# A change to a kernel

A Trainium2 kernel in raw Bass. Each change is traced through the code before it is run; then its result is given, and at the end why.

## The inputs

From the reference program:

~~~python
D_MODEL = 1024
BATCH = 1
SEQ = 512
DEPTH = 2
CHUNK = 64
Q_BLOCK = 128
N_HEADS = 8
QK_NOPE_DIM = 128
QK_ROPE_DIM = 64
V_HEAD_DIM = 128
Q_LORA_RANK = 512
KV_LORA_RANK = 256
ROPE_THETA = 10000.0
MAX_POS_OFFSET = 16384
CONV_WIDTH = 3
D_FF = ((8 * D_MODEL // 3 + 255) // 256) * 256
RMS_EPS = 1e-6
N_MLA_LAYERS = (DEPTH + 1) // 2
N_CONV_LAYERS = DEPTH // 2
MLA_IN_DIM = Q_LORA_RANK + KV_LORA_RANK + QK_ROPE_DIM
kernel_name = "hybrid_mla_shortconv_swiglu_trunk"
_drawn_inputs = setup_inputs
def setup_inputs(seed: int = 0) -> dict:
    key = jax.random.key(seed)
    ks = jax.random.split(key, 24)
    def w(k, shape, fan_in):
        return jax.random.normal(k, shape, jnp.float32) * (fan_in ** -0.5)
    def gain(k, shape):
        return 1.0 + 0.05 * jax.random.normal(k, shape, jnp.float32)
    x = jax.random.normal(ks[0], (BATCH, SEQ, D_MODEL), jnp.float32)
    offset = jax.random.randint(ks[1], (BATCH, 1), 0, MAX_POS_OFFSET, dtype=jnp.int32)
    positions = (offset + jnp.arange(SEQ, dtype=jnp.int32)[None, :]).astype(jnp.int32)
    L_a, L_b = N_MLA_LAYERS, N_CONV_LAYERS
    return {
        "x": x,
        "positions": positions,
        "mla_norm": gain(ks[2], (L_a, D_MODEL)),
        "mla_w_in": w(ks[3], (L_a, D_MODEL, MLA_IN_DIM), D_MODEL),
        "mla_g_cq": gain(ks[4], (L_a, Q_LORA_RANK)),
        "mla_g_ckv": gain(ks[5], (L_a, KV_LORA_RANK)),
        "mla_w_uq": w(ks[6], (L_a, Q_LORA_RANK, N_HEADS * (QK_NOPE_DIM + QK_ROPE_DIM)), Q_LORA_RANK),
        "mla_w_ukv": w(ks[7], (L_a, KV_LORA_RANK, N_HEADS * (QK_NOPE_DIM + V_HEAD_DIM)), KV_LORA_RANK),
        "mla_w_o": w(ks[8], (L_a, N_HEADS * V_HEAD_DIM, D_MODEL), N_HEADS * V_HEAD_DIM),
        "conv_norm": gain(ks[9], (L_b, D_MODEL)),
        "conv_w_in": w(ks[10], (L_b, D_MODEL, 3 * D_MODEL), D_MODEL),
        "conv_w": w(ks[11], (L_b, CONV_WIDTH, D_MODEL), CONV_WIDTH),
        "conv_w_out": w(ks[12], (L_b, D_MODEL, D_MODEL), D_MODEL),
        "ffn_norm": gain(ks[13], (DEPTH, D_MODEL)),
        "ffn_w_gate": w(ks[14], (DEPTH, D_MODEL, D_FF), D_MODEL),
        "ffn_w_up": w(ks[15], (DEPTH, D_MODEL, D_FF), D_MODEL),
        "ffn_w_down": w(ks[16], (DEPTH, D_FF, D_MODEL), D_FF),
        "final_norm": gain(ks[17], (D_MODEL,)),
    }
def setup_inputs(seed=0):
    import zlib
    import numpy as np
    out = dict(_drawn_inputs(seed))
    spreads = {}
    factors = {'mla_norm': 3.256,
     'mla_g_cq': 5.611,
     'mla_g_ckv': 3.639,
     'ffn_norm': 3.196,
     'conv_norm': 4.398}
    for name, (base, spread) in spreads.items():
        noise = np.random.default_rng([zlib.crc32(name.encode()), seed]).standard_normal(out[name].shape)
        drawn = base * np.exp(spread * noise) if base else spread * noise
        out[name] = __import__('jax').numpy.asarray(drawn.astype(out[name].dtype))
    for name, factor in factors.items():
        out[name] = (out[name] * factor).astype(out[name].dtype)
    return out
~~~

## The kernel

This version passes the check below. Parts that the changes do not touch are left out, as marked.

~~~python
from collections import Counter
from contextlib import ExitStack, contextmanager
import math
import numpy as np
import concourse.bass as bass
from concourse import mybir
F32 = mybir.dt.float32
F32R = mybir.dt.float32r
I32 = mybir.dt.int32
ALU = mybir.AluOpType
ACT = mybir.ActivationFunctionType
AX_X = mybir.AxisListType.X
ds = bass.ds
P = 128
SEQ = 512
TOK = SEQ // P
D = 1024
KD = D // P
HEADS, NOPE, ROPE, VDIM = 8, 128, 64, 128
QRANK, KVRANK = 512, 256
KQ, KKV = QRANK // P, KVRANK // P
D_FF = (8 * D // 3 + 255) // 256 * 256
KF = D_FF // P
CONV = 3
EPS = 1e-6
SCALE = 1.0 / math.sqrt(NOPE + ROPE)
HALF = ROPE // 2
SLOT = KD * 2 * P
PAIRS = HEADS // 2
DOWN_K = [range(0, 8), range(8, 16), range(16, KF)]
UQ_N = KQ * 2 * (NOPE + ROPE)
UKV_N = KKV * 2 * (NOPE + VDIM)
KR_N = KD * 2 * ROPE
DOWN_N = [len(ks) * 2 * P for ks in DOWN_K]
DOWN_AHEAD = (DOWN_N * 3)[2:8]
VEC_ROWS = [("mla_norm", KD), ("mla_g_cq", KQ), ("mla_g_ckv", KKV), ("ffn_norm0", KD), ("conv_norm", KD),
            ("ffn_norm1", KD), ("final_norm", KD), ("conv_w", CONV * KD)]
VEC = {}
for _name, _rows in VEC_ROWS:
    VEC[_name] = sum(r for _, r in VEC_ROWS[:len(VEC)])
N_VEC = sum(r for _, r in VEC_ROWS)
FREQ, SIGN, HALF_PI, HEAD_MASK = N_VEC, N_VEC + 1, N_VEC + 2, N_VEC + 3
N_COLS = N_VEC + 5
PT_STEP = 3 * P
QN, QR = 0, 2 * SEQ
KN = QR + SEQ
VV = KN + 2 * SEQ
PT = [VV + TOK * 2 * VDIM, VV + TOK * 2 * VDIM + TOK * PT_STEP + P]
OO = PT[1] + TOK * PT_STEP + P
CKV = OO + (HEADS - KKV) * SEQ
MASK_Q = OO + HEADS * SEQ
MASK_K = MASK_Q + P
assert MASK_K + P <= KF * SEQ
PI_BELOW = 3.1415925
ROUND = 1.5 * 2.0 ** 23
MASKED = -float(2.0 ** 93)
Q_BANKS, K_BANKS, V_BANKS, TURNED, HEAD_BANKS = (4, 5, 6), (1, 2), (4, 5), (7, 0), (3, 7)
W_O_BANKS, DOWN_BANKS, CONV_OUT_BANKS = ((4, 5), (1, 2)), ((4, 5), (6, 7)), ((0, 1), (2, 3))
ROUND_USES = dict(b0=6, b1=3, b2=3, b3=3, b4=2, b5=2, b6=1, b7=5)
PROB = [[h * 1280 + x for x in (0, 128, 384, 768)] for h in range(2)]
def two_pi_parts():
    rest, parts = 2 * math.pi, []
    for _ in range(2):
        exponent = math.floor(math.log2(rest))
        unit = 2.0 ** (exponent - 11)
        parts.append(math.floor(rest / unit) * unit)
        rest -= parts[-1]
    return parts + [rest]
class Tally:
    def __init__(self):
        self.base, self.here, self.per, self.i = Counter(), Counter(), {}, None
    def add(self, name, k=1):
        self.here[name] += k
        return self.now(name)
    def now(self, name):
        n = self.base[name] + self.here[name]
        per = self.per.get(name, 0)
        return n if self.i is None or not per else self.i * per + n
    @contextmanager
    def loop(self, engine, rounds, **per):
        self.base, self.here = self.base + self.here, Counter()
        with engine.Fori(0, rounds) as i:
            self.per, self.i = per, i
            yield i
            assert dict(+self.here) == per, (dict(self.here), per)
        self.base += Counter({k: v * rounds for k, v in per.items()})
        self.here, self.per, self.i = Counter(), {}, None
def wait(engine, semaphore, count):
    if not (isinstance(count, int) and count == 0):
        engine.wait_ge(semaphore, count)
def turned_view(t, h, qi):
    c0 = PT[h] + qi * P
    return t[:, c0:c0 + TOK * PT_STEP].rearrange("p (j c) -> p j c", j=TOK)[:, 0:qi + 1, 0:P]
def build(nc, xt, positions, vectors, weights_in, out):
    with ExitStack() as ctx:
        def sb(name, cols, dt=F32):
            return ctx.enter_context(nc.sbuf_tensor(name, [P, cols], dt))
        def sem(name):
            return ctx.enter_context(nc.semaphore(name))
        xT = sb("xT", KD * SEQ)
        a_hi, a_lo = sb("a_hi", KD * SEQ, F32R), sb("a_lo", KD * SEQ, F32R)
        mid_hi, mid_lo = sb("mid_hi", KF * SEQ, F32R), sb("mid_lo", KF * SEQ, F32R)
# ... lines 103 to 105 left out
        work = sb("work", 6 * SEQ)
# ... lines 107 to 110 left out
        ident, ones = sb("ident", P), sb("ones", P)
        vec = sb("vec", N_COLS)
        row_max, exp_bias, row_sum, row_inv = (sb(n, 8) for n in ("row_max", "exp_bias", "row_sum", "row_inv"))
# ... lines 114 to 116 left out
        bank = [ctx.enter_context(nc.psum_tensor(f"bank{b}", [P, SEQ], F32)) for b in range(8)]
        A, MID = (a_hi, a_lo), (mid_hi, mid_lo)
        LATENT = tuple(t[:, CKV:CKV + KKV * SEQ] for t in MID)
        HEAD_OUT = tuple(t[:, OO:OO + HEADS * SEQ] for t in MID)
        def tile(t, m, n=SEQ):
            return t[:, m * SEQ:m * SEQ + n]
        x_squares = [tile(work, m) for m in range(6)] + [sq[:, :], rstd[:, :]]
        def tap(t, m):
            return vec[:, VEC["conv_w"] + t * KD + m:VEC["conv_w"] + t * KD + m + 1]
        def turned_bank(qi):
            return bank[TURNED[qi % 2]][:, 0:(qi + 1) * P].rearrange("p (j c) -> p j c", c=P)
        x_loaded = [sem(f"x_loaded{j}") for j in range(KD // 2)]
# ... lines 129 to 132 left out
        w_split = [sem(f"w_split{s}") for s in range(2)]
        chunk_done = [sem(f"chunk_done{s}") for s in range(2)]
        drained = [sem(f"drained{b}") for b in range(8)]
        operand_ready = sem("operand_ready")
# ... lines 137 to 147 left out
        angles_ready, trig_done = sem("angles_ready"), sem("trig_done")
        masks_made, ones_made, ident_made = sem("masks_made"), sem("ones_made"), sem("ident_made")
        keys_done = sem("keys_done")
        rope_ready = sem("rope_ready")
        scores_done = sem("scores_done")
        max_ready = sem("max_ready")
        probs_ready = sem("probs_ready")
        probs_turned = sem("probs_turned")
        head_done = sem("head_done")
        y_ready = sem("y_ready")
        out_stored = sem("out_stored")
        step = sem("step")
        own = sem("own")
        block = ctx.enter_context(nc.Block())
        @block.sync
        def _(sp):
            T = Tally()
            def load_x(j):
                sp.dma_start(xT[:, 2 * j * SEQ:2 * (j + 1) * SEQ].rearrange("p (t s) -> p t s", t=2),
                             xt[2 * j * P:2 * (j + 1) * P, :].rearrange("(t p) s -> p t s", p=P)).then_inc(x_loaded[j], 16)
            def load(s, c, n=SLOT):
                wait(sp, w_split[s], T.add(f"slot{s}") - 1)
                sp.dma_start(raw[s][:, 0:n].rearrange("p (o n) -> p o n", o=1),
                             weights_in[ds(c, 1), :, 0:n].rearrange("o p n -> p o n")).then_inc(raw_loaded[s], 16)
            def loads(c0, rounds, sizes):
                per = len(sizes)
                with T.loop(sp, rounds, slot0=per // 2, slot1=per // 2) as i:
                    for k, n in enumerate(sizes):
                        load(k % 2, i * per + (c0 + k), n)
                return c0 + rounds * per
# ... lines 178 to 202 left out
            def do(instruction):
                instruction.then_inc(own, 1)
                n[0] += 1
                pool.wait_ge(own, n[0])
# ... lines 207 to 217 left out
        def _(pe):
            T = Tally()
            def open_bank(b):
                wait(pe, drained[b], T.add(f"b{b}") - 1)
            def taken(b):
                pe.wait_ge(drained[b], T.now(f"b{b}"))
            def product(o, lhs, rhs, start, stop):
                pe.matmul(o, lhs[0], rhs[0], start=start, stop=False, skip_group_check=True)
                pe.matmul(o, lhs[0], rhs[1], start=False, stop=False, skip_group_check=True)
                return pe.matmul(o, lhs[1], rhs[0], start=False, stop=stop, skip_group_check=True)
            def slot(s, c0):
                return w_hi[s][:, c0:c0 + P], w_lo[s][:, c0:c0 + P]
            def operand(buf, k):
                return tile(buf[0], k), tile(buf[1], k)
            def chunk(s, banks, buf, ks=range(KD), first=True, last=True, ready=None, n0=0):
                pe.wait_ge(w_split[s], T.add(f"slot{s}"))
                if first:
                    for b in banks:
                        open_bank(b)
                k_tiles(s, banks, buf, ks, first, last, ready, n0).then_inc(chunk_done[s], 1)
            def k_tiles(s, banks, buf, ks, first, last, ready=None, n0=0):
                for n, k in enumerate(ks):
                    if ready is not None:
                        pe.wait_ge(operand_ready, ready + k + 1)
                    for m, b in enumerate(banks):
                        mm = product(bank[b][:, :], slot(s, ((n0 + n) * len(banks) + m) * P), operand(buf, k),
                                     first and n == 0, last and n == len(ks) - 1)
                return mm
            def stat(b, tiles):
                if tiles:
                    pe.wait_ge(squares_added, T.add("squares", tiles))
                open_bank(b)
                pe.matmul(bank[b][:, :], ones[:, :], acc[:, :], start=True, stop=True).then_inc(stat_summed, 1)
            def token_stat(b, tiles):
                pe.wait_ge(squares_added, T.add("squares", tiles))
                open_bank(b)
                for j in range(TOK):
                    mm = pe.matmul(bank[b][:, j:j + 1], acc[:, j * P:(j + 1) * P], ones[:, 0:1], start=True, stop=True)
                mm.then_inc(stat_summed, 1)
            pe.wait_ge(ones_made, 1)
            pe.wait_ge(half_split, 1)
# ... lines 259 to 263 left out
            stat(7, 0)
            chunk(1, [2, 3], A)
            stat(6, KKV)
            chunk(0, [4, 5], A)
            chunk(1, [0], A)
            made = KD
            def keys(s):
                for h, b in enumerate(K_BANKS):
                    open_bank(b)
                    for k in range(KKV):
                        mm = product(bank[b][:, :], slot(s, (k * 4 + h) * P), operand(LATENT, k), k == 0, k == KKV - 1)
                mm.then_inc(keys_done, 1)
            def values(s):
                for j in range(TOK):
                    b = V_BANKS[j // 2]
                    if j % 2 == 0:
                        open_bank(b)
                    for k in range(KKV):
                        c = tuple(t[:, k * SEQ + j * P:k * SEQ + (j + 1) * P] for t in LATENT)
                        wv = tuple(t[:, (k * 4 + 2) * P:(k * 4 + 4) * P] for t in (w_hi[s], w_lo[s]))
                        mm = product(bank[b][:, j % 2 * 2 * VDIM:(j % 2 + 1) * 2 * VDIM], c, wv, k == 0, k == KKV - 1)
                mm.then_inc(chunk_done[s], 1)
            def scores():
                queries = [T.now("b4") - 1, T.now("b5") - 1]
                pe.wait_ge(rope_ready, T.add("rope"))
                for h in range(2):
                    pe.wait_ge(drained[Q_BANKS[h]], queries[h])
                    if h == 0:
                        taken(K_BANKS[0])
                        taken(K_BANKS[1])
                    for qi in range(TOK):
                        L = (qi + 1) * P
                        open_bank(qi)
                        o = bank[qi][:, 0:L]
                        qn = tuple(t[:, QN + h * SEQ + qi * P:QN + h * SEQ + (qi + 1) * P] for t in MID)
                        qr = tuple(t[:, QR + qi * P:QR + (qi + 1) * P] for t in MID)
                        product(o, qn, tuple(t[:, KN + h * SEQ:KN + h * SEQ + L] for t in MID), True, False)
                        product(o, qr, tuple(tile(t, KQ + KKV + h, L) for t in A), False, False)
                        pe.matmul(bank[qi][:, L - P:L], mid_hi[:, MASK_Q:MASK_Q + P], mid_hi[:, MASK_K:MASK_K + P],
                                  start=False, stop=True, skip_group_check=True).then_inc(scores_done, 1)
            def turn():
                turned = []
                for h in range(2):
                    for qi in range(TOK):
                        pe.wait_ge(probs_ready, T.add("probs"))
                        b = TURNED[qi % 2]
                        open_bank(b)
                        for j in range(qi + 1):
                            p0 = PROB[h][qi] + j * P
                            tr = pe.transpose(bank[b][:, j * P:(j + 1) * P], work[:, p0:p0 + P], ident[:, :])
                        tr.then_inc(probs_turned, 1)
                    turned.append([(b, T.now(f"b{b}")) for b in TURNED])
                return turned
            def heads(turned, values_taken):
                for b, n in values_taken:
                    pe.wait_ge(drained[b], n)
                for h, o in enumerate(HEAD_BANKS):
                    for b, n in turned[h]:
                        pe.wait_ge(drained[b], n)
                    open_bank(o)
                    for j in range(TOK):
                        v0, p0, n = VV + (j * 2 + h) * VDIM, PT[h] + j * SEQ, SEQ - j * P
                        mm = product(bank[o][:, j * P:], tuple(t[:, v0:v0 + VDIM] for t in MID),
                                     tuple(t[:, p0:p0 + n] for t in MID), j == 0, j == TOK - 1)
                    mm.then_inc(head_done, 1)
            pe.wait_ge(w_split[0], T.add("slot0"))
            pe.wait_ge(operand_ready, made + KKV)
            made += KKV
            keys(0)
            token_stat(6, KQ)
            chunk(1, Q_BANKS, A, range(KQ), ready=made)
            values(0)
            pe.wait_ge(operand_ready, made + KQ + 1)
            made += KQ + 1
            pe.wait_ge(masks_made, 1)
            pe.wait_ge(ident_made, 1)
            with T.loop(pe, PAIRS - 1, slot0=1, slot1=1, rope=1, probs=8, **ROUND_USES):
                values_taken = [(b, T.now(f"b{b}")) for b in V_BANKS]
                scores()
                chunk(0, Q_BANKS, A, range(KQ))
                turned = turn()
                pe.wait_ge(w_split[1], T.add("slot1"))
                keys(1)
                heads(turned, values_taken)
                values(1)
            values_taken = [(b, T.now(f"b{b}")) for b in V_BANKS]
            scores()
            last_two = range(HEADS - 2, HEADS)
            pe.wait_ge(w_split[0], T.add("slot0"))
            for b in W_O_BANKS[0]:
                open_bank(b)
            k_tiles(0, W_O_BANKS[0], HEAD_OUT, range(HEADS - 2), True, False)
            heads(turn(), values_taken)
            pe.wait_ge(w_split[1], T.add("slot1"))
            for b in W_O_BANKS[1]:
                open_bank(b)
            k_tiles(1, W_O_BANKS[1], HEAD_OUT, range(HEADS - 2), True, False)
            for b in HEAD_BANKS:
                taken(b)
            for s in range(2):
                k_tiles(s, W_O_BANKS[s], HEAD_OUT, last_two, False, True, n0=HEADS - 2).then_inc(chunk_done[s], 1)
            for s in range(2):
                chunk(s, W_O_BANKS[s], HEAD_OUT)
            def two_pairs(buf, ready=None):
                with T.loop(pe, 2, slot0=1, slot1=1, b0=1, b1=1, b2=1, b3=1):
                    chunk(0, [0, 1], buf, ready=ready)
                    chunk(1, [2, 3], buf)
            def ffn(made):
                chunk(0, [0, 1], A, ready=made)
                stat(4, KD)
# ... lines 374 to 395 left out
            open_bank(1)
            pe.matmul(bank[1][:, :], ones[:, :], work[:, 0:SEQ], start=True, stop=True).then_inc(rms_spread, 1)
        @block.scalar
        def _(act):
            T = Tally()
            def split(s, n=SLOT):
                k = T.add(f"slot{s}")
                act.wait_ge(raw_loaded[s], k * 16)
                wait(act, chunk_done[s], k - 1)
                act.activation(w_hi[s][:, 0:n], raw[s][:, 0:n], ACT.Copy).then_inc(hi_split[s], 1)
            def rms(b, width):
                act.wait_ge(stat_summed, T.add("stat"))
                act.activation(bank[b][:, :], bank[b][:, :], ACT.Sqrt, bias=eps[:, 0:1], scale=1.0 / width).then_inc(rms_done, 1)
            def token_rms_of(b, width):
                act.wait_ge(stat_summed, T.add("stat"))
                act.activation(token_rms[:, :], bank[b][:, 0:TOK], ACT.Sqrt, bias=eps[:, 0:1], scale=1.0 / width).then_inc(drained[b], 1)
            def take(dst, src):
                act.activation(dst, src, ACT.Copy).then_inc(hi_taken, 1)
            def square(src, dst, ring):
                wait(act, squares_added, max(0, T.add("squares") - ring))
                act.activation(dst, src, ACT.Square).then_inc(squared, 1)
            def banks_used(uses):
                for b, n in uses.items():
                    T.add(b, n)
            def square_drained(b, src, dst, ring):
                act.wait_ge(drained[b], T.add(f"b{b}"))
                square(src, dst, ring)
            def square_x(j):
                act.wait_ge(x_loaded[j], 16)
                for m in (2 * j, 2 * j + 1):
                    act.activation(x_squares[m], tile(xT, m), ACT.Square).then_inc(x_squared, 1)
            act.wait_ge(half_loaded, 16)
            act.activation(w_hi[0][:, 0:SLOT // 2], raw[0][:, 0:SLOT // 2], ACT.Copy).then_inc(half_hi, 1)
            square_x(0)
            T.add("slot0")
            act.wait_ge(raw_loaded[0], 16)
            act.activation(w_hi[0][:, SLOT // 2:], raw[0][:, SLOT // 2:], ACT.Copy).then_inc(hi_split[0], 1)
            for j in range(1, KD // 2):
                square_x(j)
# ... lines 435 to 449 left out
            act.wait_ge(angles_ready, 1)
            act.activation(sin[:, :], cos[:, :], ACT.Sin, scale=vec[:, SIGN:SIGN + 1]).then_inc(trig_done, 1)
            act.activation(cos[:, :], cos[:, :], ACT.Abs).then_inc(trig_done, 1)
            act.wait_ge(trig_done, 2)
            act.activation(cos[:, :], cos[:, :], ACT.Sin, bias=vec[:, HALF_PI:HALF_PI + 1], scale=-1.0).then_inc(trig_done, 1)
            def keys():
                act.wait_ge(keys_done, T.add("keys"))
                for h, b in enumerate(K_BANKS):
                    take(tile(mid_hi[:, KN:], h), bank[b][:, :])
            def queries(s):
                act.wait_ge(chunk_done[s], T.now(f"slot{s}"))
                for h in range(2):
                    take(tile(mid_hi[:, QN:], h), bank[Q_BANKS[h]][:, :])
            def values(s):
                act.wait_ge(chunk_done[s], T.now(f"slot{s}"))
                for h, b in enumerate(V_BANKS):
                    take(tile(mid_hi[:, VV:], h), bank[b][:, :])
            def exps(h):
                for qi in range(TOK):
                    act.wait_ge(max_ready, T.add("max"))
                    k, L = h * TOK + qi, (qi + 1) * P
                    act.activation(work[:, PROB[h][qi]:PROB[h][qi] + L], bank[qi][:, 0:L], ACT.Exp, bias=exp_bias[:, k:k + 1],
                                   scale=query_scale[:, qi:qi + 1], accum_out=row_sum[:, k:k + 1]).then_inc(drained[qi], 1)
            def turned():
                for h in range(2):
                    for qi in range(TOK):
                        act.wait_ge(probs_turned, T.add("turned"))
                        take(turned_view(mid_hi, h, qi), turned_bank(qi))
            keys()
            token_rms_of(6, QRANK)
            queries(1)
            values(0)
            banks_used(dict(b1=1, b2=1, b4=2, b5=2, b6=2))
            with T.loop(act, PAIRS - 1, slot0=1, slot1=1, keys=1, max=8, turned=8, **ROUND_USES):
                exps(0)
                split(0, UQ_N)
                exps(1)
                split(1, UKV_N)
                queries(0)
                turned()
                keys()
                values(1)
                banks_used(ROUND_USES)
            exps(0)
            split(0)
            exps(1)
            split(1)
            turned()
            banks_used(dict(b0=6, b1=2, b2=2, b3=3, b7=5))
            def residuals(banks, per, sizes, last=False):
                chunks = KD // 2 * per
                for c in range(chunks):
                    pair = c // per
                    if c % per == per - 1:
                        for h, b in enumerate(banks[pair % len(banks)]):
                            square_drained(b, tile(xT, 2 * pair + h), tile(work, 4 + h), 2)
                    if not last or c < chunks - 2:
                        split(c % 2, sizes[c % len(sizes)])
            def silus():
                act.wait_ge(drained[1], T.add("b1"))
                for b in range(2):
                    act.activation(tile(work, 2 + b), tile(work, b), ACT.Silu).then_inc(silu_done, 1)
            def ffn(last):
                split(0)
                rms(4, D)
                silus()
                split(1)
                with T.loop(act, KF // 2 - 1, slot0=1, slot1=1, b1=1):
                    split(0)
                    silus()
                    split(1)
                banks_used(dict(b0=KF // 2, b2=KF // 2, b3=KF // 2, b4=1))
                residuals(DOWN_BANKS, 3, DOWN_AHEAD, last)
            residuals(W_O_BANKS, 1, [SLOT])
            ffn(False)
            for c in range(12):
                if c % 3 == 2:
                    for b in range(2):
                        act.wait_ge(drained[4 + b], T.add(f"b{4 + b}"))
                        act.activation(tile(work, 2 + b), tile(work, 4 + b), ACT.Copy,
                                       scale=tap(CONV - 1, c // 3 * 2 + b)).then_inc(taps_started, 1)
                split(c % 2)
                if c == 0:
# ... lines 533 to 538 left out
        def _(v):
            T = Tally()
            def do(instruction):
                instruction.then_inc(step, 1)
                T.add("step")
            def settle():
                v.wait_ge(step, T.now("step"))
            def drain(b, instruction):
                instruction.then_inc(drained[b], 1)
                T.add(f"b{b}")
            def ready(instruction):
                instruction.then_inc(operand_ready, 1)
                T.add("operand")
            def all_ready():
                v.wait_ge(operand_ready, T.now("operand"))
            def landed(*banks):
                for b in banks:
                    v.wait_ge(drained[b], T.now(f"b{b}"))
            def done(s):
                v.wait_ge(chunk_done[s], T.now(f"slot{s}"))
            def split(s, n=SLOT):
                v.wait_ge(hi_split[s], T.add(f"slot{s}"))
                v.tensor_tensor(w_lo[s][:, 0:n], raw[s][:, 0:n], w_hi[s][:, 0:n], ALU.subtract).then_inc(w_split[s], 1)
            def gain(name, m):
                return vec[:, ds(m + VEC[name], 1)] if not isinstance(m, int) else vec[:, VEC[name] + m:VEC[name] + m + 1]
            def at(t, m):
                return t[:, ds(m * SEQ, SEQ)]
            def normed(name, ms):
                for m in ms:
                    do(v.tensor_scalar(at(a_hi, m), at(xT, m), gain(name, m), None, ALU.mult))
                settle()
                for m in ms:
                    ready(v.scalar_tensor_tensor(at(a_lo, m), at(xT, m), gain(name, m), at(a_hi, m).bitcast(F32),
                                                 ALU.mult, ALU.subtract))
            def clear_acc():
                wait(v, squares_added, T.now("squares"))
                do(v.memset(acc[:, :], 0.0))
                settle()
            def add_squares(buffers):
                for buf in buffers:
                    wait(v, squares_added, T.now("squares"))
                    v.wait_ge(squared, T.add("squares"))
                    v.tensor_tensor(acc[:, :], acc[:, :], buf, ALU.add).then_inc(squares_added, 1)
            def inverse_rms(b, dst=None):
                v.wait_ge(rms_done, T.add("rms"))
                if dst is None:
                    do(v.reciprocal(bank[b][:, :], bank[b][:, :]))
                    settle()
                else:
                    drain(b, v.reciprocal(dst[:, :], bank[b][:, :]))
                    landed(b)
            def scaled(m, b):
                drain(b, v.tensor_tensor(tile(work, m), bank[b][:, :], rstd[:, :], ALU.mult))
            def lo(dst, src, hi):
                return v.tensor_tensor(dst, src, hi, ALU.subtract)
            def rotate(dst, tmp, src, b=None):
                do(v.tensor_tensor(dst, src, cos[:, :], ALU.mult))
                for to, of in ((slice(0, ROPE), slice(ROPE, P)), (slice(ROPE, P), slice(0, ROPE))):
                    part = v.tensor_tensor(tmp[to, :], src[of, :], sin[of, :], ALU.mult)
                    if to.start and b is not None:
                        drain(b, part)
                        landed(b)
                    else:
                        do(part)
                settle()
                do(v.tensor_tensor(dst, dst, tmp, ALU.add))
                settle()
# ... lines 606 to 608 left out
            v.memset(mask_q[:, 0:P // 2], 1.0)
            v.memset(mask_q[:, P // 2:P], 0.0)
            v.memset(mask_k[:, 0:P // 2], 0.0)
            v.memset(mask_k[:, P // 2:P], MASKED).then_inc(masks_made, 1)
            v.wait_ge(vectors_loaded, 16)
            for j in range(KD // 2):
                v.wait_ge(x_loaded[j], 16)
                normed("mla_norm", [2 * j, 2 * j + 1])
                if j == 0:
                    v.wait_ge(half_hi, 1)
                    v.tensor_tensor(w_lo[0][:, 0:SLOT // 2], raw[0][:, 0:SLOT // 2], w_hi[0][:, 0:SLOT // 2], ALU.subtract).then_inc(half_split, 1)
                if j == 1:
                    v.wait_ge(hi_split[0], T.add("slot0"))
                    v.tensor_tensor(w_lo[0][:, SLOT // 2:], raw[0][:, SLOT // 2:], w_hi[0][:, SLOT // 2:], ALU.subtract).then_inc(w_split[0], 1)
            split(1)
            angle, turns = cos[:, :], sin[:, :]
            v.wait_ge(positions_loaded, 16)
            do(v.tensor_copy(angle, turns.bitcast(I32)))
# ... lines 627 to 629 left out
            for unit in (2048.0, 1.0):
# ... lines 631 to 634 left out
                for part in two_pi_parts():
                    do(v.scalar_tensor_tensor(angle, turns, -part * unit, angle, ALU.mult, ALU.add))
                    settle()
            v.tensor_scalar(angle, angle, PI_BELOW, -PI_BELOW, ALU.min, ALU.max).then_inc(angles_ready, 1)
            inverse_rms(7, rstd)
            done(0)
# ... lines 641 to 665 left out
                ready(lo(tile(LATENT[1], t), tile(work, KQ + t), tile(LATENT[0], t)))
            done(0)
            scaled(2, 4)
            scaled(3, 5)
            add_squares([sq[:, :]] * 2)
            split(0, UKV_N)
            done(1)
            for t in range(KQ):
                do(v.tensor_scalar(tile(a_hi, t), tile(work, t), gain("mla_g_cq", t), None, ALU.mult))
                settle()
                ready(v.scalar_tensor_tensor(tile(a_lo, t), tile(work, t), gain("mla_g_cq", t), tile(a_hi, t).bitcast(F32),
                                             ALU.mult, ALU.subtract))
            split(1, UQ_N)
            def taken():
                v.wait_ge(hi_taken, T.add("taken"))
            def keys():
                for h, b in enumerate(K_BANKS):
                    taken()
                    drain(b, lo(tile(mid_lo[:, KN:], h), bank[b][:, :], tile(mid_hi[:, KN:], h)))
            def queries():
                for h in range(2):
                    b = Q_BANKS[h]
                    taken()
                    drain(b, lo(tile(mid_lo[:, QN:], h), bank[b][:, :], tile(mid_hi[:, QN:], h)))
            def rotary_queries():
                dst = tile(work, 5)
                rotate(dst, sq[:, :], bank[Q_BANKS[2]][:, :], b=Q_BANKS[2])
                do(v.tensor_copy(tile(mid_hi[:, QR:], 0), dst))
                settle()
                lo(tile(mid_lo[:, QR:], 0), dst, tile(mid_hi[:, QR:], 0)).then_inc(rope_ready, 1)
                T.add("rope")
            def values():
                for h, b in enumerate(V_BANKS):
                    taken()
                    drain(b, lo(tile(mid_lo[:, VV:], h), bank[b][:, :], tile(mid_hi[:, VV:], h)))
            def row_maxima(h):
                for qi in range(TOK):
                    k, L = h * TOK + qi, (qi + 1) * P
                    v.wait_ge(scores_done, T.add("scores"))
                    do(v.tensor_reduce(row_max[:, k:k + 1], bank[qi][:, 0:L], AX_X, ALU.max))
                    settle()
                    v.tensor_scalar(exp_bias[:, k:k + 1], row_max[:, k:k + 1], query_scale[:, qi:qi + 1], -1.0,
                                    ALU.mult, ALU.mult).then_inc(max_ready, 1)
            def normalised(h):
                for qi in range(TOK):
                    k, p0 = h * TOK + qi, PROB[h][qi]
                    v.wait_ge(drained[qi], T.add(f"b{qi}"))
                    do(v.reciprocal(row_inv[:, k:k + 1], row_sum[:, k:k + 1]))
                    settle()
                    pr = work[:, p0:p0 + (qi + 1) * P]
                    v.tensor_scalar(pr, pr, row_inv[:, k:k + 1], None, ALU.mult).then_inc(probs_ready, 1)
            def turned():
                for h in range(2):
                    for qi in range(TOK):
                        taken()
                        drain(TURNED[qi % 2], lo(turned_view(mid_lo, h, qi), turned_bank(qi), turned_view(mid_hi, h, qi)))
            def heads(o):
                for h, b in enumerate(HEAD_BANKS):
                    v.wait_ge(head_done, T.add("heads"))
                    do(v.tensor_copy(HEAD_OUT[0][:, ds(o + h * SEQ, SEQ)], bank[b][:, :]))
                settle()
                for h, b in enumerate(HEAD_BANKS):
                    hi_t, lo_t = (t[:, ds(o + h * SEQ, SEQ)] for t in HEAD_OUT)
                    drain(b, lo(lo_t, bank[b][:, :], hi_t))
            keys()
            all_ready()
            scaled(0, 0)
            landed(0)
            v.wait_ge(trig_done, 3)
            rotate(tile(work, 1), tile(work, 2), tile(work, 0))
            for h in range(2):
                own_dims = vec[:, HEAD_MASK + h:HEAD_MASK + h + 1]
# ... lines 738 to 746 left out
                    ready(ins)
            all_ready()
            v.wait_ge(drained[6], T.add("b6"))
            do(v.reciprocal(query_scale[:, :], token_rms[:, :]))
            settle()
            do(v.tensor_scalar(query_scale[:, :], query_scale[:, :], SCALE, None, ALU.mult))
            queries()
            rotary_queries()
            values()
            settle()
            with T.loop(v, PAIRS - 1, slot0=1, slot1=1, taken=14, step=22, scores=8, heads=2, rope=1, **ROUND_USES) as i:
                row_maxima(0)
                normalised(0)
                split(0, UQ_N)
                row_maxima(1)
                normalised(1)
                split(1, UKV_N)
                queries()
                turned()
                keys()
                v.wait_ge(rope_ready, T.now("rope"))
                done(0)
                rotary_queries()
                values()
                heads(i * (2 * SEQ))
            row_maxima(0)
            normalised(0)
            split(0)
            row_maxima(1)
            normalised(1)
            split(1)
            turned()
            heads((HEADS - 2) * SEQ)
            def residual(banks, ms, name):
                for b, m in zip(banks, ms):
                    drain(b, v.tensor_tensor(at(xT, m), bank[b][:, :], at(xT, m), ALU.add))
                landed(*banks)
                if name:
                    normed(name, ms)
                add_squares([tile(work, 4), tile(work, 5)])
            def two_pairs(name):
                with T.loop(v, 2, slot0=1, slot1=1, b0=1, b1=1, b2=1, b3=1, step=4, squares=4, operand=4) as i:
                    for s in range(2):
                        done(s)
                        residual([2 * s, 2 * s + 1], [i * 4 + (2 * s + k) for k in range(2)], name)
                        split(s)
            def ffn_round(f, first=False):
                done(0)
                all_ready()
# ... lines 796 to 812 left out
            def inner_operands(f, w):
                for b in range(2):
                    do(v.tensor_copy(at(mid_hi, f + b), tile(work, w + b)))
                settle()
                for b in range(2):
                    ready(lo(at(mid_lo, f + b), tile(work, w + b), at(mid_hi, f + b)))
# ... lines 819 to 822 left out
                def down_round(m, last):
                    for c in range(6):
                        if c % 3 == 2:
                            pair = c // 3
                            done(c % 2)
                            residual([4 + 2 * pair, 5 + 2 * pair], [m + (2 * pair + k) for k in range(2)], name)
                        if not (last and c >= 4):
                            split(c % 2, DOWN_AHEAD[c])
# ... lines 831 to 891 left out
def columns(w, cols):
    return w.reshape(-1, P, w.shape[1])[:, :, cols].transpose(1, 0, 2).reshape(P, -1)
def weight_stream(w):
    def span(c0, n=2 * P):
        return list(range(c0, c0 + n))
# ... lines 897 to 902 left out
    def pair(weight, h, parts):
        return columns(weight, [c for at, n in parts for g in (h, h + 1) for c in span(g * sum(n for _, n in parts) + at, n)])
# ... lines 905 to 924 left out
def kernel(**inputs):
# ... lines 926 to 930 left out
    for c, chunk in enumerate(chunks):
# ... lines 932 to 935 left out
    constants = np.stack([np.tile(freq, P // HALF), np.repeat([1, -1], P // 2), np.full(P, math.pi / 2),
                          np.tile(np.repeat([1, 0], HALF), 2), np.tile(np.repeat([0, 1], HALF), 2)])
# ... lines 938 to 946 left out
    args = {n: nc.dram_tensor(n, a.shape, mybir.dt.from_np(a.dtype), kind="ExternalInput").ap() for n, a in arrays.items()}
    out = nc.dram_tensor("out", (D, SEQ), F32, kind="ExternalOutput").ap()
# ... lines 949 to 952 left out
~~~

## The check

Each version is built for the chip and then run in the instruction-level simulator with its race detector on. The run must end, and the outputs must be finite and agree with the reference within bounds. A version can fail by a data race, a semaphore race, a deadlock, NaN or inf, wrong values, a read of memory that it has not written, or a refusal by the build. The simulator fills memory that was never written with NaN and refuses most reads of bytes that still belong to an earlier tile. The race detector takes semaphore waits and drains, with what follows from them, as order. Queue order serves between TensorE's matmuls and transposes, except in the row-tile case below; on another engine it does not order a compute instruction's write after an earlier compute instruction's read, whatever the distance. It also counts as data races, when nothing orders them, two engines on one PSUM bank and 32-partition quadrant, reads included; two matmuls from different row tiles of one tiling mode into one bank and quadrant; and two Pool instructions in which different Q7 cores both read or both write the same 16 partitions, the cores being counted from each operand's start partition. A wait on an engine's compute instruction covers its earlier compute instructions. Most reads of SBUF or PSUM bytes last written under another tensor's name are refused, padding included.

## Change 1, to the kernel above

~~~diff
--- before.py
+++ after.py
@@ -151,6 +151,8 @@
         rope_ready = sem("rope_ready")
         scores_done = sem("scores_done")
         max_ready = sem("max_ready")
+        rotary_done = sem("rotary_done")
+        inverse_ready = sem("inverse_ready")
         probs_ready = sem("probs_ready")
         probs_turned = sem("probs_turned")
         head_done = sem("head_done")
@@ -267,12 +269,24 @@
             chunk(0, [4, 5], A)
             chunk(1, [0], A)
             made = KD
-            def keys(s):
-                for h, b in enumerate(K_BANKS):
-                    open_bank(b)
-                    for k in range(KKV):
-                        mm = product(bank[b][:, :], slot(s, (k * 4 + h) * P), operand(LATENT, k), k == 0, k == KKV - 1)
-                mm.then_inc(keys_done, 1)
+            def key(s, h):
+                b = K_BANKS[h]
+                open_bank(b)
+                for k in range(KKV):
+                    mm = product(bank[b][:, :], slot(s, (k * 4 + h) * P), operand(LATENT, k), k == 0, k == KKV - 1)
+                if h == 1:
+                    mm.then_inc(keys_done, 1)
+            def query(s, m, ready=None):
+                b = Q_BANKS[m]
+                open_bank(b)
+                for k in range(KQ):
+                    if ready is not None:
+                        pe.wait_ge(operand_ready, ready + k + 1)
+                    mm = product(bank[b][:, :], slot(s, (k * 3 + m) * P), operand(A, k), k == 0, k == KQ - 1)
+                if m == 2:
+                    mm.then_inc(rotary_done, 1)
+                if m == 1:
+                    mm.then_inc(chunk_done[s], 1)
             def values(s):
                 for j in range(TOK):
                     b = V_BANKS[j // 2]
@@ -301,19 +315,16 @@
                         product(o, qr, tuple(tile(t, KQ + KKV + h, L) for t in A), False, False)
                         pe.matmul(bank[qi][:, L - P:L], mid_hi[:, MASK_Q:MASK_Q + P], mid_hi[:, MASK_K:MASK_K + P],
                                   start=False, stop=True, skip_group_check=True).then_inc(scores_done, 1)
-            def turn():
-                turned = []
-                for h in range(2):
-                    for qi in range(TOK):
-                        pe.wait_ge(probs_ready, T.add("probs"))
-                        b = TURNED[qi % 2]
-                        open_bank(b)
-                        for j in range(qi + 1):
-                            p0 = PROB[h][qi] + j * P
-                            tr = pe.transpose(bank[b][:, j * P:(j + 1) * P], work[:, p0:p0 + P], ident[:, :])
-                        tr.then_inc(probs_turned, 1)
-                    turned.append([(b, T.now(f"b{b}")) for b in TURNED])
-                return turned
+            def turn(h, tiles):
+                for qi in tiles:
+                    pe.wait_ge(probs_ready, T.add("probs"))
+                    b = TURNED[qi % 2]
+                    open_bank(b)
+                    for j in range(qi + 1):
+                        p0 = PROB[h][qi] + j * P
+                        tr = pe.transpose(bank[b][:, j * P:(j + 1) * P], work[:, p0:p0 + P], ident[:, :])
+                    tr.then_inc(probs_turned, 1)
+                return [(b, T.now(f"b{b}")) for b in TURNED]
             def heads(turned, values_taken):
                 for b, n in values_taken:
                     pe.wait_ge(drained[b], n)
@@ -329,39 +340,64 @@
             pe.wait_ge(w_split[0], T.add("slot0"))
             pe.wait_ge(operand_ready, made + KKV)
             made += KKV
-            keys(0)
+            key(0, 0)
+            key(0, 1)
             token_stat(6, KQ)
-            chunk(1, Q_BANKS, A, range(KQ), ready=made)
             values(0)
+            pe.wait_ge(w_split[1], T.add("slot1"))
+            query(1, 2, ready=made)
+            query(1, 0)
+            query(1, 1)
             pe.wait_ge(operand_ready, made + KQ + 1)
             made += KQ + 1
             pe.wait_ge(masks_made, 1)
             pe.wait_ge(ident_made, 1)
+            taken(4)
+            taken(5)
             with T.loop(pe, PAIRS - 1, slot0=1, slot1=1, rope=1, probs=8, **ROUND_USES):
                 values_taken = [(b, T.now(f"b{b}")) for b in V_BANKS]
                 scores()
-                chunk(0, Q_BANKS, A, range(KQ))
-                turned = turn()
+                pe.wait_ge(w_split[0], T.add("slot0"))
+                query(0, 2)
+                turn(0, (0, 1))
+                query(0, 0)
+                turned0 = turn(0, (2, 3))
+                query(0, 1)
+                turn(1, (0, 1))
                 pe.wait_ge(w_split[1], T.add("slot1"))
-                keys(1)
-                heads(turned, values_taken)
+                key(1, 0)
+                turned1 = turn(1, (2, 3))
+                key(1, 1)
+                heads((turned0, turned1), values_taken)
                 values(1)
             values_taken = [(b, T.now(f"b{b}")) for b in V_BANKS]
             scores()
-            last_two = range(HEADS - 2, HEADS)
+            def output(s, m, ks):
+                b = W_O_BANKS[s][m]
+                if ks[0] == 0:
+                    open_bank(b)
+                for k in ks:
+                    mm = product(bank[b][:, :], slot(s, (k * 2 + m) * P), operand(HEAD_OUT, k), k == 0, k == HEADS - 1)
+                return mm
+            early, half = range(HEADS - 2), (HEADS - 2) // 2
             pe.wait_ge(w_split[0], T.add("slot0"))
-            for b in W_O_BANKS[0]:
-                open_bank(b)
-            k_tiles(0, W_O_BANKS[0], HEAD_OUT, range(HEADS - 2), True, False)
-            heads(turn(), values_taken)
+            output(0, 0, early)
+            turn(0, (0, 1))
+            output(0, 1, early)
+            turned0 = turn(0, (2, 3))
             pe.wait_ge(w_split[1], T.add("slot1"))
-            for b in W_O_BANKS[1]:
-                open_bank(b)
-            k_tiles(1, W_O_BANKS[1], HEAD_OUT, range(HEADS - 2), True, False)
+            output(1, 0, early[:half])
+            turn(1, (0, 1))
+            output(1, 0, early[half:])
+            turned1 = turn(1, (2, 3))
+            output(1, 1, early[:half])
+            heads((turned0, turned1), values_taken)
+            output(1, 1, early[half:])
             for b in HEAD_BANKS:
                 taken(b)
             for s in range(2):
-                k_tiles(s, W_O_BANKS[s], HEAD_OUT, last_two, False, True, n0=HEADS - 2).then_inc(chunk_done[s], 1)
+                output(s, 0, range(HEADS - 2, HEADS))
+                output(s, 1, range(HEADS - 2, HEADS)).then_inc(chunk_done[s], 1)
             for s in range(2):
                 chunk(s, W_O_BANKS[s], HEAD_OUT)
             def two_pairs(buf, ready=None):
@@ -470,31 +506,44 @@
                     k, L = h * TOK + qi, (qi + 1) * P
                     act.activation(work[:, PROB[h][qi]:PROB[h][qi] + L], bank[qi][:, 0:L], ACT.Exp, bias=exp_bias[:, k:k + 1],
                                    scale=query_scale[:, qi:qi + 1], accum_out=row_sum[:, k:k + 1]).then_inc(drained[qi], 1)
-            def turned():
-                for h in range(2):
-                    for qi in range(TOK):
-                        act.wait_ge(probs_turned, T.add("turned"))
-                        take(turned_view(mid_hi, h, qi), turned_bank(qi))
+            def normalised(h):
+                for qi in range(TOK):
+                    act.wait_ge(inverse_ready, T.add("inverse"))
+                    k, pr = h * TOK + qi, work[:, PROB[h][qi]:PROB[h][qi] + (qi + 1) * P]
+                    act.activation(pr, pr, ACT.Copy, scale=row_inv[:, k:k + 1]).then_inc(probs_ready, 1)
+            def turned(h, tiles):
+                for qi in tiles:
+                    act.wait_ge(probs_turned, T.add("turned"))
+                    take(turned_view(mid_hi, h, qi), turned_bank(qi))
             keys()
             token_rms_of(6, QRANK)
+            values(0)
             queries(1)
-            values(0)
+            split(0, UQ_N)
             banks_used(dict(b1=1, b2=1, b4=2, b5=2, b6=2))
-            with T.loop(act, PAIRS - 1, slot0=1, slot1=1, keys=1, max=8, turned=8, **ROUND_USES):
+            with T.loop(act, PAIRS - 1, slot0=1, slot1=1, keys=1, max=8, inverse=8, turned=8, **ROUND_USES):
                 exps(0)
-                split(0, UQ_N)
+                normalised(0)
                 exps(1)
+                normalised(1)
+                turned(0, (0, 1))
                 split(1, UKV_N)
+                turned(0, (2, 3))
                 queries(0)
-                turned()
+                turned(1, (0, 1))
+                turned(1, (2, 3))
                 keys()
+                split(0)
                 values(1)
                 banks_used(ROUND_USES)
             exps(0)
-            split(0)
+            normalised(0)
             exps(1)
+            normalised(1)
+            turned(0, (0, 1))
             split(1)
-            turned()
+            turned(0, (2, 3))
+            turned(1, range(TOK))
             banks_used(dict(b0=6, b1=2, b2=2, b3=3, b7=5))
             def residuals(banks, per, sizes, last=False):
                 chunks = KD // 2 * per
@@ -612,11 +661,11 @@
             v.memset(mask_k[:, P // 2:P], MASKED).then_inc(masks_made, 1)
             v.wait_ge(vectors_loaded, 16)
             for j in range(KD // 2):
-                v.wait_ge(x_loaded[j], 16)
-                normed("mla_norm", [2 * j, 2 * j + 1])
                 if j == 0:
                     v.wait_ge(half_hi, 1)
                     v.tensor_tensor(w_lo[0][:, 0:SLOT // 2], raw[0][:, 0:SLOT // 2], w_hi[0][:, 0:SLOT // 2], ALU.subtract).then_inc(half_split, 1)
+                v.wait_ge(x_loaded[j], 16)
+                normed("mla_norm", [2 * j, 2 * j + 1])
                 if j == 1:
                     v.wait_ge(hi_split[0], T.add("slot0"))
                     v.tensor_tensor(w_lo[0][:, SLOT // 2:], raw[0][:, SLOT // 2:], w_hi[0][:, SLOT // 2:], ALU.subtract).then_inc(w_split[0], 1)
@@ -669,13 +718,13 @@
             scaled(3, 5)
             add_squares([sq[:, :]] * 2)
             split(0, UKV_N)
+            split(1, UQ_N)
             done(1)
             for t in range(KQ):
                 do(v.tensor_scalar(tile(a_hi, t), tile(work, t), gain("mla_g_cq", t), None, ALU.mult))
                 settle()
                 ready(v.scalar_tensor_tensor(tile(a_lo, t), tile(work, t), gain("mla_g_cq", t), tile(a_hi, t).bitcast(F32),
                                              ALU.mult, ALU.subtract))
-            split(1, UQ_N)
             def taken():
                 v.wait_ge(hi_taken, T.add("taken"))
             def keys():
@@ -689,6 +738,7 @@
                     drain(b, lo(tile(mid_lo[:, QN:], h), bank[b][:, :], tile(mid_hi[:, QN:], h)))
             def rotary_queries():
                 dst = tile(work, 5)
+                v.wait_ge(rotary_done, T.now("rope") + 1)
                 rotate(dst, sq[:, :], bank[Q_BANKS[2]][:, :], b=Q_BANKS[2])
                 do(v.tensor_copy(tile(mid_hi[:, QR:], 0), dst))
                 settle()
@@ -706,19 +756,15 @@
                     settle()
                     v.tensor_scalar(exp_bias[:, k:k + 1], row_max[:, k:k + 1], query_scale[:, qi:qi + 1], -1.0,
                                     ALU.mult, ALU.mult).then_inc(max_ready, 1)
-            def normalised(h):
+            def inverse_sums(h):
                 for qi in range(TOK):
-                    k, p0 = h * TOK + qi, PROB[h][qi]
+                    k = h * TOK + qi
                     v.wait_ge(drained[qi], T.add(f"b{qi}"))
-                    do(v.reciprocal(row_inv[:, k:k + 1], row_sum[:, k:k + 1]))
-                    settle()
-                    pr = work[:, p0:p0 + (qi + 1) * P]
-                    v.tensor_scalar(pr, pr, row_inv[:, k:k + 1], None, ALU.mult).then_inc(probs_ready, 1)
-            def turned():
-                for h in range(2):
-                    for qi in range(TOK):
-                        taken()
-                        drain(TURNED[qi % 2], lo(turned_view(mid_lo, h, qi), turned_bank(qi), turned_view(mid_hi, h, qi)))
+                    v.reciprocal(row_inv[:, k:k + 1], row_sum[:, k:k + 1]).then_inc(inverse_ready, 1)
+            def turned(h, tiles):
+                for qi in tiles:
+                    taken()
+                    drain(TURNED[qi % 2], lo(turned_view(mid_lo, h, qi), turned_bank(qi), turned_view(mid_hi, h, qi)))
             def heads(o):
                 for h, b in enumerate(HEAD_BANKS):
                     v.wait_ge(head_done, T.add("heads"))
@@ -728,6 +774,7 @@
                     hi_t, lo_t = (t[:, ds(o + h * SEQ, SEQ)] for t in HEAD_OUT)
                     drain(b, lo(lo_t, bank[b][:, :], hi_t))
             keys()
+            values()
             all_ready()
             scaled(0, 0)
             landed(0)
@@ -750,32 +797,33 @@
             do(v.reciprocal(query_scale[:, :], token_rms[:, :]))
             settle()
             do(v.tensor_scalar(query_scale[:, :], query_scale[:, :], SCALE, None, ALU.mult))
+            rotary_queries()
             queries()
-            rotary_queries()
-            values()
-            settle()
-            with T.loop(v, PAIRS - 1, slot0=1, slot1=1, taken=14, step=22, scores=8, heads=2, rope=1, **ROUND_USES) as i:
+            split(0, UQ_N)
+            with T.loop(v, PAIRS - 1, slot0=1, slot1=1, taken=14, step=14, scores=8, heads=2, rope=1, **ROUND_USES) as i:
                 row_maxima(0)
-                normalised(0)
-                split(0, UQ_N)
+                inverse_sums(0)
                 row_maxima(1)
-                normalised(1)
+                inverse_sums(1)
+                turned(0, (0, 1))
                 split(1, UKV_N)
+                turned(0, (2, 3))
+                v.wait_ge(rope_ready, T.now("rope"))
+                rotary_queries()
                 queries()
-                turned()
+                turned(1, range(TOK))
                 keys()
-                v.wait_ge(rope_ready, T.now("rope"))
-                done(0)
-                rotary_queries()
+                split(0)
+                heads(i * (2 * SEQ))
                 values()
-                heads(i * (2 * SEQ))
             row_maxima(0)
-            normalised(0)
-            split(0)
+            inverse_sums(0)
             row_maxima(1)
-            normalised(1)
+            inverse_sums(1)
+            turned(0, (0, 1))
             split(1)
-            turned()
+            turned(0, (2, 3))
+            turned(1, range(TOK))
             heads((HEADS - 2) * SEQ)
             def residual(banks, ms, name):
                 for b, m in zip(banks, ms):
~~~

### Trace

**Step 1, the hunks in order.**
- New semaphores `rotary_done` and `inverse_ready`.
- PE: `keys` becomes `key(s, h)`. `query(s, m)` replaces `chunk(.., Q_BANKS, ..)`, with `rotary_done` after m=2 and `chunk_done[s]` after m=1.
- PE: `turn` now takes one head and a list of tiles (banks 7, 0).
- PE: the prologue order becomes keys, `token_stat`, values, queries 2, 0, 1, with `taken(4)` and `taken(5)` before the loop. The loop and the w_o part are interleaved with turns.
- ACT: `normalised` moves here (`work`, `row_inv`, `probs_ready`). `values(0)` now precedes `queries(1)`. Slot 0 is split one step ahead.
- DVE: the first half-split moves before the first `normed`.
- DVE: `split(1, UQ_N)` moves above `done(1)`.
- DVE: `rotary_queries` waits on `rotary_done`; `inverse_sums` replaces `normalised`; `values` moves up; loop order and `step=14` change.

**Step 2, banks 4 and 5.** Does `queries = [T.now("b4") - 1, ...]` still name the queries? In the prologue the order is now values, then query, so now−1 would name the values. `taken(4)` and `taken(5)` wait for the full count before the loop. Inside the loop, `query(0, ..)` opens 4 and 5 before `values(1)`, so on later rounds now−1 is the query. `values_taken` takes the newest count. This is consistent.

**Step 3, `turn` split in parts.** Each call adds to `probs`: 2+2+2+2 = 8, matching `probs=8`. Bank 0 per round is scores 1, plus the turn tiles qi=1 and 3 for two heads (4), which gives 5. The sixth is the opening for `scores`/`turn`/`ROUND_USES`, and must be counted exactly: `TURNED=(7, 0)`, so qi 0 and 2 use bank 7, and qi 1 and 3 use bank 0. `scores` opens bank 0 once for each of two heads, which is 2, plus 4, giving 6. Bank 7 gets 4 turns plus one head, 5. Both agree with `ROUND_USES`. The snapshots `turned0` and `turned1` are taken after the second part of each head, so they cover all four tiles.

**Step 4, rotary ordering in the loop.** DVE now runs `rotary_queries` before `queries`, with `done(0)` gone. The write of `mid_hi[:, QR:]` must follow this round's `scores`. The wait `v.wait_ge(rotary_done, T.now("rope") + 1)` is 1 in the prologue and 2, 3, 4 in rounds 0 to 2. PE gives one increment in the prologue and one per round, after `scores` in its stream. A wait on an engine's compute instruction covers its earlier compute instructions, so the QR reads are covered. The destination is work tile 5, columns 2560 to 3071. The highest probability column is 1280+768+512 = 2560, so there is no overlap.

**Step 5, ACT normalisation.** `row_inv` is written by DVE with `inverse_ready`, and ACT waits for 1..8 per round. ACT reads its own exponent output; DVE's `inverse_ready` follows its wait on `drained[qi]`, which the exponent incremented, so that read after write is ordered through DVE. The scale operand is a [P, 1] SBUF pointer, which ScalarE accepts. DVE steps per round: 8 maxima, rotary 5 or so, heads 2. `rotate` with a bank does 1 + 1 + 1 (the second half goes to `drain`) = 3, the copy makes 4, and 8+4+2 = 14. The constant holds.

**Step 6, slot 0 one ahead.** ACT's `split(0, UQ_N)` before the loop waits `chunk_done[0]` ≥ k−1, which is `values(0)`; that has run by then. In the loop `queries(0)` waits `T.now("slot0")`, with the early split in the base, which names this round's `query(0, 1)`. The in-loop `split(0)` covers 2048 columns, while `UQ_N` is 1536. The tail of `raw[0]` is older but was written by the full first chunk, and no query reads it.

**Step 7, `split(1, UQ_N)` above `done(1)`.** The lines are now:

`split(0, UKV_N)`, `split(1, UQ_N)`, `done(1)`, then the loop that writes `a_hi` and calls `ready(...)`.

`split` does `v.wait_ge(hi_split[s], T.add(f"slot{s}"))`, so it advances DVE's own count. `done` does `v.wait_ge(chunk_done[s], T.now(f"slot{s}"))`. Does the move change the number that `done(1)` waits for? It does: by one.

Now with numbers. The printed PE uses of slot 1 in the prologue are `chunk(1, [2, 3], A)` as the first, `chunk(1, [0], A)` as the second, and the queries as the third. DVE's slot 1 splits are the `split(1)` after the x loop, one in the lines left out (the second PE chunk needs it), and `split(1, UQ_N)` as the third. Before the change `done(1)` therefore waited for 2, the end of `chunk(1, [0], A)`, the last reader of the normalised x in `a_hi`. After it, `T.now("slot1")` is 3.

**Step 8, who supplies the third `chunk_done[1]`?** On PE it is `query(1, 1)`, through `if m == 1: mm.then_inc(chunk_done[s], 1)`. PE reaches it after `query(1, 2, ready=made)`, which has `pe.wait_ge(operand_ready, ready + k + 1)`. By then `made` is KD + KKV = 10, so the first wait is for 11. Who brings `operand_ready` to 11? KD=8 come from the x tiles and 2 from `ready(lo(tile(LATENT[1], t), ...))`. The eleventh is the first `ready(v.scalar_tensor_tensor(tile(a_lo, t), ...))`, which stands in DVE's stream after `done(1)`. The later `ready(ins)` for the rotary keys stands further on still.

So DVE waits at `done(1)` for `query(1, 1)`, PE stands in `query(1, 2)` on `operand_ready` ≥ 11, and that increment lies behind DVE's wait. Nothing else increments `chunk_done[1]`.

**Step 9, can the unseen lines rescue this?** Suppose the hidden PE lines held hp further slot 1 chunks before the queries. PE's query wait would be `w_split[1]` ≥ 3+hp, and DVE must make 3+hp splits by the end of `split(1, UQ_N)`, the last before the loop. `done(1)` would then wait for 3+hp, and only the query chunk gives that increment. The balance holds whatever hp is. A slot 1 split kept outside `T` is the only escape, and the later `T.now` uses leave little room for it.

Does DVE reach `done(1)` at all? ACT's hi split for the third slot 1 load waits `chunk_done[1]` ≥ 2, which the w_in chunks meet without the queries, so `split(1, UQ_N)` completes. ACT, meanwhile, stops in `values(0)` or `queries(1)`, behind the same cycle.

**Step 10, remaining places.** The half-split moved before `normed` waits `half_hi`, which ACT gives without DVE, so it causes no cycle. In the w_o part, `output` uses index `(k * 2 + m) * P`, equal to the old `((n0 + n) * 2 + m) * P`. `early[:half]` begins at 0 and opens the bank, while `early[half:]` does not reopen it. `start` is only at k == 0, and each bank holds one group at a time.

**Step 11, weighing.** The bank counts, step counts and probability hand-offs all close. The wait at `done(1)` does not: it asks for a chunk whose operands are produced after it on the same engine. It is met in the prologue on every schedule, before the pair loop, so no later fault could come first. The forecast is a hang of DVE against PE.

Verdict before the run: it deadlocks (chance of passing: 3 in 100).

### Result

The version deadlocked.

~~~text
DeadlockException: Deadlock detected!
simulate(): machine quiescent with 54 timeline(s) still parked — deadlock:
  core 0 I-3226: parked on SemWait { wait: SyncWait { sync_type: semaphore, id: 116, ant_name: Some("chunk_done1"), wait_mode: sem_ge_imm, wait_value: Some(3), wait_reg: None }, receive_overhead_ns: 8 }
  core 0 I-3814: parked on SemWait { wait: SyncWait { sync_type: semaphore, id: 116, ant_name: Some("chunk_done1"), wait_mode: sem_ge_imm, wait_value: Some(3), wait_reg: None }, receive_overhead_ns: 7 }
[cut]
~~~

## Trying a fix

Steps 7 and 8 found this fault. Both printed messages name `chunk_done1` with `wait_value: Some(3)`, matching `done(1)` after the moved `split(1, UQ_N)` and likely ACT's `queries(1)`. The repair restores 2 to `done(1)`. Taking `done(1)` before that split keeps the split ahead of the query normalisation.

~~~diff
--- before.py
+++ after.py
@@ -719,6 +719,6 @@
             add_squares([sq[:, :]] * 2)
             split(0, UKV_N)
+            done(1)
             split(1, UQ_N)
-            done(1)
             for t in range(KQ):
                 do(v.tensor_scalar(tile(a_hi, t), tile(work, t), gain("mla_g_cq", t), None, ALU.mult))
~~~

`done(1)` now waits for 2, the end of `chunk(1, [0], A)`, so the `a_hi` writes stay guarded and `operand_ready` can reach 11. The split behind it needs ACT's copy, which itself waits for the same two chunks, so no new cycle forms. The slot, step and bank totals are unchanged. The remaining risk is a race in the reordered pair loop that the hang hid; the printed waits on banks 4, 5 and 7 and on `work` appear to close there. Chance of passing: 88 in 100.

The patched version passed the check.

The pass confirms that `done(1)` ahead of the split ends the hang and that no second fault lay behind it in the simulator; the patched version was not run on a chip. The patch cures the fault and adds no needless order: the scalar engine's copy for that split already waits for the same two chunks. The scalar engine's prologue calls of `split` for slot 1 are in left-out lines, so this rests on the printed `wait(act, chunk_done[s], k - 1)` with `k` equal to 3. The split stays ahead of the `KQ` loop, so nothing of the change is given up. The printed lines show no other place to mend.

## Why change 1 failed

The deciding rule comes from the code: `split` advances the running count with `T.add`, and `done` reads it with `T.now`, so a wait written as `done(s)` and meant for the previous use of a slot has to be taken before the split for the next. Before the change `split(1, UQ_N)` stood after the `KQ` loop. A chip would hang too; the Trainium skill's page on debugging hangs lists unsatisfiable semaphore waits as a cause.

The trace in hindsight. The forecast of a deadlock was right; steps 7 and 8 decided it.

Step 3 is false where it says "Bank 0 per round is scores 1": `scores` opens bank 0 once per head, so 2, and 2 + 4 = 6, the total that the step itself later reaches. Step 4 is off by one where it calls 2560 the highest probability column: 1280 + 768 + 512 = 2560 is the exclusive end and the highest column is 2559, so work tile 5, which begins at 2560, still does not overlap.

Step 8 is too wide where it says that nothing else increments `chunk_done[1]`: the earlier slot 1 chunks give the first two increments, and `values(1)` in the loop gives another, but it stands behind `query(1, 2)` in the same stream, so the cycle holds.

Step 7 rested on a left-out slot 1 split on the vector engine, and step 9 left open one kept outside `T`. The value in the message bears out the count of step 7. The patched version keeps what steps 2 to 6 and 10 traced, and it passed, so their conclusions stand in the simulator.

To carry over. When a split or load that advances a running count is moved across a wait that reads the same count, recompute the waited number and check whether the increment it now names depends on work the waiting engine issues later.
